# A change to a kernel

A Trainium2 kernel in raw Bass. Each change is traced through the code before it is run; then its result is given, and at the end why.

## The inputs

From the reference program:

~~~python
D_MODEL = 2048
BATCH = 1
SEQ = 256
DEPTH = 1
PLE_DIM = 256
ATTN_HEADS = 16
ATTN_KV_HEADS = 4
ATTN_HEAD_DIM = 64
ATTN_GROUP = ATTN_HEADS // ATTN_KV_HEADS
ATTN_Q_WIDTH = ATTN_HEADS * ATTN_HEAD_DIM
ATTN_KV_WIDTH = ATTN_KV_HEADS * ATTN_HEAD_DIM
WINDOW = 128
ATTN_BLOCK = 128
ROPE_THETA = 10000.0
HGRN_WIDTH = D_MODEL // 2
HGRN_EXPAND = 128
HGRN_HEADS = HGRN_WIDTH // HGRN_EXPAND
HGRN_DK = HGRN_EXPAND
HGRN_DV = HGRN_WIDTH // HGRN_HEADS
HGRN_CHUNK = 64
D_FF = ((8 * D_MODEL + 3 * 256 - 1) // (3 * 256)) * 256
RMS_EPS = 1e-6
IN_SIZES = (ATTN_Q_WIDTH, ATTN_KV_WIDTH, ATTN_KV_WIDTH,
            HGRN_HEADS * HGRN_DK, HGRN_HEADS * HGRN_DK, HGRN_HEADS * HGRN_DV, HGRN_HEADS * HGRN_DV,
            D_MODEL, D_MODEL)
IN_WIDTH = sum(IN_SIZES)
HEAD_DIM = 128
N_HEADS_A = 8
N_HEADS_B = 8
MIX_WIDTH = (N_HEADS_A + N_HEADS_B) * HEAD_DIM
KV_RANK = 256
IDX_HEADS = 16
IDX_DIM = 64
TOPK_MAX = 256
N_BUCKETS = 32
MAX_DISTANCE = 128
D_FF_2 = 5632
EPS = 1e-6
def setup_inputs(seed=0):
    out = dict(first_inputs(seed))
    for name, value in second_inputs(seed + 1).items():
        if name != "x":
            out[name + "_2"] = value
    return out
def setup_inputs(seed=0):
    import zlib
    import numpy as np
    out = dict(_drawn_inputs(seed))
    spreads = {}
    factors = {'hgrn_gnorm': 3.204,
     'g_mix_post': 3.331,
     'g_ffn_pre': 3.302,
     'g_ffn_post': 4.448,
     'g_ple_pre': 8.0,
     'g_ple_post': 4.571,
     'kv_norm_g_2': 8.0,
     'fgate_b_2': 64.0,
     'norm1_g_2': 5.098,
     'norm2_g_2': 8.0,
     'conv_b_2': 7.944,
     'final_g_2': 7.93}
    for name, (base, spread) in spreads.items():
        noise = np.random.default_rng([zlib.crc32(name.encode()), seed]).standard_normal(out[name].shape)
        drawn = base * np.exp(spread * noise) if base else spread * noise
        out[name] = __import__('jax').numpy.asarray(drawn.astype(out[name].dtype))
    for name, factor in factors.items():
        out[name] = (out[name] * factor).astype(out[name].dtype)
    return out
~~~

## The kernel

This version passes the check below. Parts that the changes do not touch are left out, as marked.

~~~python
from contextlib import ExitStack
import numpy as np
import concourse.bass as bass
from concourse import mybir
F32 = mybir.dt.float32
F32R = mybir.dt.float32r
U8 = mybir.dt.uint8
I32 = mybir.dt.int32
ALU = mybir.AluOpType
ACT = mybir.ActivationFunctionType
AX = mybir.AxisListType
P = 128
T = 256
D = 2048
NC = D // P
DFF = 5632
NF = DFF // P
UT = 8
UW = UT * P
RAW = 4
BT = 4
BW = BT * P
SPL = 6
LOOK = 5
# ... lines 25 to 32 stand in the diff
TOPK = 64
LEVELS = [64, 32, 16, 8, 4, 2, 1]
AQ, AK, AV, HQ, HF, HI, HG, GA, GB = 0, 1024, 1280, 1536, 2560, 3584, 4608, 5632, 7680
BQ0, BKV, BIQ, BIK, BIW, FQ, FK, FV, FB = 0, 1024, 1280, 2304, 2368, 2384, 3408, 4432, 5456
def columns(fields):
    at, out = 0, {}
    for name, n in fields:
        out[name] = (at, at + n)
        at += n
    return out, at
PCOL, NPRM = columns([
    ("g_mix_pre", 16), ("g_mix_post", 16), ("g_ffn_pre", 16), ("g_ffn_post", 16), ("g_ple_pre", 16),
    ("g_ple_post", 16), ("norm1", 16), ("norm2", 16), ("final", 16), ("kvg", 2), ("gnorm", 1),
    ("lb", 16), ("sinks", 16), ("fb", 1), ("cw", 3 * 88), ("cb", 88), ("t5", 8)])
CCOL, NCST = columns([
    ("ident", 128), ("ones", 256), ("sw", 384), ("causal", 384), ("reset", 256), ("eps", 1), ("freq", 1)])
def head_cols(base, h, half):
    return list(range(base + 64 * h + 32 * half, base + 64 * h + 32 * half + 32))
def block1_columns():
    def nat(base, i):
        return list(range(base + P * i, base + P * i + P))
    out = {}
    for half in range(2):
        out["k", half] = sum((head_cols(AK, j, half) for j in range(4)), [])
        for g in range(4):
            out["q", g, half] = sum((head_cols(AQ, 4 * j + g, half) for j in range(4)), [])
    for i in range(2):
        out["v", i] = nat(AV, i)
    for name, base, n in (("hq", HQ, 8), ("hf", HF, 8), ("hi", HI, 8), ("hg", HG, 8), ("ga", GA, 16), ("gb", GB, 16)):
        for i in range(n):
            out[name, i] = nat(base, i)
    return out
def block2_columns():
    def nat(base, i):
        return list(range(base + P * i, base + P * i + P))
    out = {}
    for name, base, n in (("aq", BQ0, 8), ("kv", BKV, 2), ("iq", BIQ, 8), ("bq", FQ, 8), ("bk", FK, 8), ("bv", FV, 8)):
        for i in range(n):
            out[name, i] = nat(base, i)
    m = [-1] * P
    m[0:64] = range(BIK, BIK + 64)
    m[64:80] = range(BIW, BIW + 16)
    m[96:104] = range(FB, FB + 8)
    out["misc",] = m
    return out
def tile_lists():
    def abreast(name, keys):
        return [(name, key, c) for c in range(NC) for key in keys]
    mix1 = abreast("w_in", [("k", 0), ("k", 1), ("v", 0)])
    keys = [("v", 1)]
    for g in range(4):
        keys += [("q", g, 0), ("q", g, 1)]
    for half in range(2):
        for name in ("hf", "hq", "hi"):
            keys += [(name, 4 * half + i) for i in range(4)]
    keys += [("ga", i) for i in range(16)]
    for key in keys:
        mix1 += [("w_in", key, c) for c in range(NC)]
    for f, part in ((0, range(8)), (1, range(8, NC))):
        for n in part:
            mix1 += [("w_attn_branch", n, c) for c in range(8)]
        for h in range(4 * f, 4 * f + 4):
            mix1 += [("w_in", ("hg", h), c) for c in range(NC)]
    for n in range(NC + 1):
        if n < NC:
            mix1 += [("w_in", ("gb", n), c) for c in range(NC)]
        if n:
            mix1 += [("w_hgrn_branch", n - 1, c) for c in range(8)]
    mix1 += abreast("w_out", range(3))
    for n in range(3, NC):
        mix1 += [("w_out", n, c) for c in range(NC)]
    def ffn(up, down):
        out, made = abreast(up, [0, NF, 1]) + [(up, NF + 1, c) for c in range(NC)], 2
        for a, b in PARTS:
            while made < min(b + 1, NF):
                out += [(up, made, c) for c in range(NC)]
                out += [(up, NF + made, c) for c in range(NC)]
                made += 1
            for n in range(NC):
                if (b, n) == (NF, 0):
# ... lines 113 to 122 left out
    keys = [("iq", i) for i in range(2, 8)] + [("kv", i) for i in range(2)] + [("aq", i) for i in range(8)]
# ... lines 124 to 132 left out
    for half in range(2):
        for n in range(NC):
            mix2 += [("w_o_2", n, 8 * half + c) for c in range(8)]
# ... lines 136 to 141 left out
        self.sem, self.items, self.count, self.seen = sem, [], 0, {}
# ... lines 143 to 174 left out
        self.ap, self.free, self.held = ap, [], False
class Ring:
# ... lines 177 to 190 left out
    def give(self, s, free):
        s.held, s.free = False, free
class Later:
    r = None
def program(nc, d, out):
    ctx = ExitStack()
    with ctx:
# ... lines 198 to 205 left out
        X = sb("X", [P, NC, T])
# ... lines 207 to 220 left out
        W = Ring([b[:, :] for b in banks[0:3]])
        S = [Slot(b[:, :]) for b in banks[3:8]]
        TMP = Ring([tmp_t[:, i, :] for i in range(3)])
        U = Ring([u_t[:, i, :] for i in range(NU)])
# ... lines 225 to 230 left out
        def col(name, i=0, rows=slice(0, P)):
            a = PCOL[name][0] + i
            return prm[rows, a:a + 1]
        def const(name, a=0, b=None, rows=slice(0, P)):
            lo_, hi_ = CCOL[name]
            return cst[rows, lo_ + a:(hi_ if b is None else lo_ + b)]
        ident = const("ident")
        ones = const("ones", 0, P)
        def load(queue, name, dst, src, *waits):
            s = sem(name)
            queue.dma(lambda e: e.dma_start(dst, src), s, *waits)
            return (s, 16)
        def tt(o, a, b, op):
            return lambda e: e.tensor_tensor(o, a, b, op)
# ... lines 245 to 263 left out
        def mm(o, l, r, start, stop):
            return lambda e: e.matmul(o, l, r, start=start, stop=stop, skip_group_check=True)
# ... lines 266 to 269 left out
        for name, n in phases:
            base = len(unit_src)
            unit_src += [(name, i) for i in range(units_of(n))]
            tile_batch += [(base * (UT // BT) + i // BT, i % BT) for i in range(n)]
# ... lines 274 to 278 left out
        def fetch_unit(u):
            name, i = unit_src[u]
            r = u % RAW
            src = d[name][i]
            state["fetch"] += 1
            sp.dma(lambda e: e.dma_start(raw[:, r, :], src), raw_sem[r],
                   lo_tok[(u - RAW + 1) * (UT // BT) - 1] if u >= RAW else None)
        def split_batch(b):
# ... lines 287 to 291 left out
            src = raw[:, u % RAW, part * BW:(part + 1) * BW]
            free = pe_done[b - SPL] if b >= SPL else None
            t = act(acp(hi[:, s, :], src), (raw_sem[u % RAW], 16 * (u // RAW + 1)), free)
            lo_tok[b] = dve(tt(lo[:, s, :], src, hi[:, s, :].bitcast(F32), ALU.subtract), t, free)
# ... lines 296 to 313 left out
        def next_tile():
# ... lines 315 to 322 left out
            part = slice(pos * P, (pos + 1) * P)
            return hi[:, b % SPL, part], lo[:, b % SPL, part], b, ends
        def groups(rhs, n, evicts, bks=None):
            bks = bks or [W.next() for _ in evicts]
            settle(lambda: all(b.free is not None for b in bks))
            toks = [None] * len(bks)
            for i in range(n):
                for k, bank in enumerate(bks):
# ... lines 331 to 333 left out
                    pe(mm(bank.ap, wh, ap, i == 0, False), lo_tok[u], t, bank.free if i == 0 else None, mark=False)
                    toks[k] = pe(mm(bank.ap[:, T:2 * T], wl, ap[:, 0:T], False, last), mark=last or ends)
                    if ends:
                        pe_done[u] = toks[k]
            for bank, tok, evict in zip(bks, toks, evicts):
# ... lines 339 to 343 left out
        def pause(n):
            for _ in range(n):
                yield
        def evict_to(bank, tok, o, free=None, r=None, scale=None):
# ... lines 348 to 353 left out
            TMP.give(s, [t])
# ... lines 355 to 364 left out
        def evict_u(bank, tok, r=None):
            while not U.has():
                yield
            u = U.take()
            t = yield from evict_to(bank, tok, u.ap, u.free, r)
            return u, t
        def split_to(dst, src, g, tok, free):
            h, l = dst[:, 0:T], dst[:, T:2 * T]
            if g is None:
                t = act(acp(h, src), tok, free)
                yield
                return dve(tt(l, src, h.bitcast(F32), ALU.subtract), t, free)
            t = act(fn_(h, src, ACT.Identity, scale=g), tok, free)
            yield
            return dve(stt(l, src, g, h.bitcast(F32), ALU.mult, ALU.subtract), t, free)
# ... lines 380 to 385 left out
        def split_bank(dst, src, bank, tok, free):
            h = dst[..., 0:T]
            t = act(acp(h, src), tok, free)
            yield
            t = dve(tt(dst[..., T:2 * T], src, h.bitcast(F32), ALU.subtract), t, free)
            bank.free = [t]
            return t
        class Squares:
            def __init__(self, n=NC):
                self.slot, self.tok, self.left, self.end = ACC.next(), None, n, None
            def add(self, src, tok):
                s = SQ.next()
                self.left -= 1
                t = act(fn_(s.ap, src, ACT.Square), tok, s.free)
# ... lines 400 to 408 left out
        def rms(squares, n, bank):
# ... lines 410 to 412 left out
            pe(mm(p, ones, squares.slot.ap, True, False), squares.tok, bank.free, mark=False)
            t = pe(mm(p, ones, s.ap, False, True), t)
# ... lines 415 to 427 left out
        def rms_later(squares, n, bank, holder):
            def go():
                while squares.left:
                    yield
                yield from pause(5)
# ... lines 433 to 438 left out
        def table(tok_list, tensor, base=0):
            def rhs(i):
                settle(lambda: tok_list[i] is not None)
                return tensor[:, base + i, :], tok_list[i]
# ... lines 443 to 480 left out
        a_qa = [[region(o_ + 512 * g + 256 * i, 256) for i in range(2)] for g in range(4)]
        a_ka = [region(o_ + 2048 + 256 * i, 256) for i in range(2)]
# ... lines 483 to 497 left out
        MAGIC = 12582912.0
        TWO_PI = 2.0 * np.pi
        c1 = 6.28125
        c2 = float(np.array([np.float32(TWO_PI - c1).view(np.uint32) & np.uint32(0xFFFFF000)], np.uint32).view(np.float32)[0])
        c3 = float(np.float32(TWO_PI - c1 - c2))
        def turn(dst, shift, t):
            t = dve(ts(nn, ang, float(np.float32(1.0 / TWO_PI)), shift, ALU.mult, ALU.add), t)
            t = dve(ts(nn, nn, MAGIC, None, ALU.add), t)
            t = dve(ts(nn, nn, -MAGIC, None, ALU.add), t)
            yield
            t = dve(stt(rr, nn, -c1, ang, ALU.mult, ALU.add), t)
            t = dve(stt(rr, nn, -c2, rr, ALU.mult, ALU.add), t)
            t = dve(stt(rr, nn, -c3, rr, ALU.mult, ALU.add), t)
            yield
            t = dve(ts(rr, rr, float(TWO_PI * shift), 3.1415925, ALU.add, ALU.min), t)
            t = dve(ts(rr, rr, -3.1415925, None, ALU.max), t)
            yield
            yield
            return act(fn_(dst, rr, ACT.Sin), t)
        rot = {}
        def rotation_side():
            yield from pause(6)
            t = dve(cp(pf, posi), t_pos)
            t = dve(ts(ang, pf, const("freq"), None, ALU.mult), t)
            yield
            t = yield from turn(a_sin, 0.0, t)
            yield
            rot["t"] = yield from turn(a_cos, 0.25, t)
            yield
            t_lvl.append(dve(cp(lvl[:, :, :].rearrange("p n t -> p (n t)"), lvl_f), t_lf))
        sides.append(rotation_side())
        sc = small
        lb0, lb1 = prm[:, PCOL["lb"][0]:PCOL["lb"][0] + 8], prm[:, PCOL["lb"][0] + 8:PCOL["lb"][1]]
        mx, e0, e1, lbs, oml = (sc[:, 8 * i:8 * i + 8] for i in range(5))
        lbt = {}
        def bounds_side():
            yield from pause(18)
            t = dve(tt(mx, lb0, lb1, ALU.max))
            ta = dve(tt(e0, lb0, mx, ALU.subtract), t)
            tb = dve(tt(e1, lb1, mx, ALU.subtract), t)
            yield
            yield
            ta = act(fn_(e0, e0, ACT.Exp), ta)
            tb = act(fn_(e1, e1, ACT.Exp), tb)
            yield
            t = dve(tt(e1, e0, e1, ALU.add), ta, tb)
            t = dve(lambda e: e.reciprocal(e1, e1), t)
            t = dve(tt(lbs, e0, e1, ALU.mult), t)
            lbt["t"] = dve(ts(oml, lbs, -1.0, 1.0, ALU.mult, ALU.add), t)
        sides.append(bounds_side())
        z = nc.dram_tensor("t5rows", [8, P, 512], F32, kind="Internal").ap()
        oh = a_oh[0:32, :]
        t5s = a_t5[0:8, :]
        t_oh = load(sp, "s_oh", oh, d["onehot"])
        t5c = prm[0:32, PCOL["t5"][0]:PCOL["t5"][1]]
        t5 = {}
        def table_side():
            yield from pause(5)
            t = pe(mm(S[4].ap[0:8, :], t5c, oh, True, True), t_oh, S[4].free)
            yield from pause(3)
            t = act(acp(t5s, S[4].ap[0:8, :]), t)
            S[4].free = [t]
            t5["z"] = load(pool, "s_z", z, t5s.unsqueeze(1).to_broadcast([8, P, 512]), t)
        sides.append(table_side())
        kv = {}
        def ev_rope(key, outs, i):
            def go(bank, tok):
                t = yield from evict_to(bank, tok, outs[i], None, pre)
                kv[key, i] = t
                if i == 0:
                    return
                a, b = outs
                while "t" not in rot:
                    yield
                while not U.has(4):
                    yield
                m = [U.take() for _ in range(4)]
                t1 = pool(tt(m[0].ap, b, a_sin, ALU.mult), t, kv[key, 0], m[0].free, rot["t"])
                t2 = pool(tt(m[1].ap, a, a_sin, ALU.mult), m[1].free)
                t3 = dve(tt(m[2].ap, a, a_cos, ALU.mult), t, m[2].free, rot["t"])
# ... lines 578 to 585 stand in the diff
            return go
        def turned(u, t, dst, bank, free, done):
            b = bank
            while b.held:
                yield
            b.held = True
            yield
            for k in range(2):
                t2 = pe(tr(b.ap[:, k * P:(k + 1) * P], u.ap[:, k * P:(k + 1) * P], ident), t, b.free)
            U.give(u, [t2])
            yield
            yield
            t3 = act(acp(dst, b.ap[:, 0:2 * P].rearrange("p (k n) -> p k n", k=2)), t2, free)
            b.free, b.held = [t3], False
            done(t3)
        def ev_turned(dst, r, free, done):
            def go(bank, tok):
                u, t = yield from evict_u(bank, tok, r)
                yield
                yield from turned(u, t, dst, S[4], free, done)
            return go
        def softmax(s_ap, H, tok, sc_, sink=None):
            st, nm, sm, es = (sc_[:, 2 * H * i:2 * H * i + 2 * H] for i in range(4))
            t1 = dve(lambda e: e.tensor_reduce(st[:, 0:H], s_ap[:, :, 0:P], AX.X, ALU.max), tok)
            t2 = dve(lambda e: e.tensor_reduce(st[:, H:2 * H], s_ap[:, :, P:3 * P], AX.X, ALU.max), tok)
            if sink is not None:
                sk = sink.unsqueeze(1).to_broadcast([P, 2, H])
                v = lambda a: a.rearrange("p (i h) -> p i h", i=2)
                t2 = dve(tt(v(st), v(st), sk, ALU.max), t1, t2)
# ... lines 615 to 621 stand in the diff
                    t5 = act(fn_(part, part, ACT.Exp, bias=nm[:, i * H + h:i * H + h + 1],
# ... lines 623 to 629 stand in the diff
            for i in range(2):
# ... lines 631 to 637 stand in the diff
                for i, c in enumerate((0, P, 2 * P)):
                    t = pe(tr(b.ap[:, i * P:(i + 1) * P], s_ap[:, h, c:c + P], ident), tok, b.free)
            yield
            yield
# ... lines 642 to 648 stand in the diff
        att_done = []
        def attention_side(w):
            sa, pa, bks = a_s[w], a_pt[w], S[2 * w:2 * w + 2]
# ... lines 652 to 667 stand in the diff
                    b.free = [t2]
                a = PCOL["sinks"][0] + 4 * j + 2 * gp
                t = yield from softmax(sa, 2, t2, small[:, 40 + 16 * w:56 + 16 * w], prm[:, a:a + 2])
                s_tok, t = yield from turn_probs(sa, pa, bks, t, pt_free)
                s_free = [s_tok]
                b = bks[0]
                v0, v1 = (a_vt[:, k, 64 * j:64 * j + 64] for k in range(2))
                for i in range(2):
                    o = b.ap[64 * i:64 * i + 64, 0:T]
                    pe(mm(o[:, 0:P], v0, pa[:, i, 0:P], True, True), t, b.free, kv["v", 0], kv["v", 1], mark=False)
                    pe(mm(o[:, P:T], v0, pa[:, i, P:2 * P], True, False), mark=False)
                    t2 = pe(mm(o[:, P:T], v1, pa[:, i, 2 * P:3 * P], False, True))
                pt_free = [t2]
                yield
                yield
                ya_tok[2 * j + gp] = t3 = yield from split_bank(HS[:, 2 * j + gp, :], b.ap[:, 0:T], b, t2, None)
            att_done.extend([t3, t2])
            att["left"] -= 1
        hh = [{n: a[:, 1024 * i:1024 * i + 1024] for i, n in enumerate(("q", "k", "b", "v"))} for a in hg_area]
        htok, hdone, h_on = {}, {}, {}
        def ev_hf(h):
            f, i = h // 4, h % 4
            def go(bank, tok):
                u, t = yield from evict_u(bank, tok, pre)
                yield
                while not t_lvl or "z" not in t5:
                    yield
                free = [t_lvl, t5["z"]]
                w = slice(T * i, T * i + T)
                k = hh[f]["k"][:, w]
                htok[h, "s"] = act(fn_(hh[f]["b"][:, w], u.ap, ACT.Sigmoid), t, free)
                tb = act(fn_(k, u.ap, ACT.Sigmoid, scale=-1.0), t)
                U.give(u, [tb])
                yield
                while "t" not in lbt:
                    yield
                htok[h, "k"] = dve(ts(k, k, oml[:, h:h + 1], None, ALU.mult), tb, lbt["t"])
            return go
        def ev_hq(h):
            f, i = h // 4, h % 4
            def go(bank, tok):
                u, t = yield from evict_u(bank, tok, pre)
                yield
                while not U.has():
                    yield
                s = U.take()
                ta = act(fn_(s.ap, u.ap, ACT.Sigmoid), t, s.free)
                yield
                q = hh[f]["q"][:, T * i:T * i + T]
                t = htok[h, "q"] = dve(stt(q, u.ap, float(P ** -0.5), s.ap, ALU.mult, ALU.mult), ta,
                                       [t_lvl, t5["z"]])
                U.give(u, [t])
                U.give(s, [t])
            return go
        def ev_hi(h):
            f, i = h // 4, h % 4
            v = hh[f]["v"].rearrange("p (t n) -> p t n", t=2)[:, :, i * P:(i + 1) * P]
            return ev_turned(v, pre, [t_lvl, t5["z"]], lambda t: htok.__setitem__((h, "v"), t))
        st4 = a_st.rearrange("p (n t) -> p n t", t=P)
        st01 = a_st01.rearrange("p (h t) -> p h t", h=4)
        stz = []
        stages = [128] + LEVELS + [0]
        def hgrn_side(f):
            A = hh[f]
            heads = range(4 * f, 4 * f + 4)
            while att["left"] or (f and "pv" not in hdone):
                yield
            if f == 0:
                stz.append(dve(lambda e: e.memset(a_st, 0.0), att_done))
            prior = [att_done, hdone.get("pv")]
            yield
            yield
            while not all((h, x) in htok for h in heads for x in ("s", "q", "k", "v")):
                yield
            for i, h in enumerate(heads):
                w = slice(T * i, T * i + T)
                t = act(fn_(a_arg[1][:, w], A["b"][:, w], ACT.Ln, scale=oml[:, h:h + 1], bias=lbs[:, h:h + 1]),
                        htok[h, "s"], lbt["t"], prior)
                if i % 2:
                    yield
            yield
            yield
            for i, h in enumerate(heads):
                w = slice(T * i, T * i + T)
# ... lines 752 to 762 left out
            def differences(n):
                m = stages[n]
                if m:
                    src = a_bf if m >= 64 else A["b"]
                    v = lambda a: a.rearrange("p (n w) -> p n w", w=2 * m)
                    mid = v(src)[:, :, m - 1:m].to_broadcast([P, 1024 // (2 * m), 2 * m])
                    at[n]["d"] = pool(tt(v(a_arg[n % 2]), v(src), mid, ALU.subtract), tb, arg_free[n % 2])
# ... lines 770 to 786 left out
            def sums(n):
# ... lines 788 to 791 left out
                if m == 128:
                    for i in range(4):
                        t = pe(mm(pair[0].ap[:, i * P:(i + 1) * P], left[:, T * i:T * i + P],
                                  right[:, T * i + P:T * i + T], True, True), tk, pair[0].free)
                elif m:
                    for i in range(8):
                        x = i * P
                        now_ = right[:, x:x + P].rearrange("p (n w) -> p n w", w=2 * m)[:, :, m:2 * m]
                        t = pe(mm(pair[0].ap[:, 64 * i:64 * i + 64], left[:, x:x + P], now_, True, True),
                               tk, pair[0].free)
                else:
                    for k, b in enumerate(pair):
                        for i in range(4):
                            x = (4 * k + i) * P
                            t = pe(mm(b.ap[:, i * P:(i + 1) * P], left[:, x:x + P], right[:, x:x + P], True, True),
# ... lines 807 to 809 left out
            def places(n):
# ... lines 811 to 819 left out
                if m:
# ... lines 821 to 823 left out
                    src = pair[0].ap.rearrange("p (i n w) -> p i n w", i=8, w=m)
                    at[n]["c"] = dve(lambda e: e.copy_predicated(o, mk, src), t, stz, t_lvl, prior, before)
# ... lines 826 to 840 left out
            t4 = at[-1]["c"]
            vt = A["v"].rearrange("p (t n) -> p t n", t=2)
            sqs = []
            for k in range(2):
                b = S[k]
                for i2 in range(2):
# ... lines 847 to 849 left out
                    pe(mm(o[:, 0:P], v0, st4[:, 2 * i, :], True, True), t4, b.free, toks, mark=False)
                    pe(mm(o[:, P:T], v0, st01[:, i, :], True, False), mark=False)
                    t = pe(mm(o[:, P:T], v1, st4[:, 2 * i + 1, :], False, True))
                sqs.append([t, b])
            b_free = [at[n]["d"] for n in range(len(stages) - 1)]
            hdone["pv"] = [t, t4, arg_free, qk_free, b_free]
            yield
            yield
            for k, (tk, b) in enumerate(sqs):
                oq = A["q"][:, 512 * k:512 * k + 512]
                sqb = A["b"][:, 512 * k:512 * k + 512]
                t5_ = act(acp(oq, b.ap), tk, qk_free)
                b.free = [t5_]
                sqs[k] = (act(fn_(sqb, oq, ACT.Square), t5_, b_free), sqb, oq)
                yield
            yield
            for k, (t5_, sqb, oq) in enumerate(sqs):
                b = S[2 + k]
                sqs[k] = (pe(mm(b.ap, ones, sqb, True, True), t5_, b.free), sqb, oq)
# ... lines 869 to 887 left out
        def ev_hg(h):
            def go(bank, tok):
                u, t = yield from evict_u(bank, tok, pre)
                yield
                while not U.has():
                    yield
                s = U.take()
# ... lines 895 to 901 left out
                U.give(s, [t])
                yield
                yh_tok[h] = yield from split_to(HS[:, 8 + h, :], u.ap, None, t, None)
                U.give(u, [yh_tok[h]])
# ... lines 906 to 913 left out
        def ev_v(i):
            return ev_turned(a_vt[:, :, i * P:(i + 1) * P], pre, None, lambda t: kv.__setitem__(("v", i), t))
        groups(xrhs, NC, [ev_rope("k", a_ka, 0), ev_rope("k", a_ka, 1), ev_v(0)])
# ... lines 917 to 921 left out
        for g in range(4):
            for i in range(2):
                group(xrhs, NC, ev_rope(("q", g), a_qa[g], i))
# ... lines 925 to 938 left out
        def ev_wa(n):
            def go(bank, tok):
                u, t = yield from evict_u(bank, tok)
                ga_tok[n] = t = dve(tt(X[:, n, :], X[:, n, :], u.ap, ALU.mult), t, ga_tok[n])
                U.give(u, [t])
# ... lines 944 to 946 left out
        def ev_wb(n):
            def go(bank, tok):
# ... lines 949 to 953 left out
                U.give(g, [t])
                m_tok[n] = dve(tt(X[:, n, :], X[:, n, :], u.ap, ALU.add), t, ga_tok[n])
                U.give(u, [m_tok[n]])
# ... lines 957 to 987 left out
        def proj(n, slot, bank):
            for k in range(2):
                o = bank.ap[:, T * k:T * k + T]
                for c in range(2):
                    wh, wl, u, ends = next_tile()
                    h, l = HS[:, slot + c, 0:T], HS[:, slot + c, T:2 * T]
                    pe(mm(o, wh, h, c == 0, False), lo_tok[u], p_tok, bank.free, mark=False)
                    pe(mm(o, wh, l, False, False), mark=False)
                    t = pe(mm(o, wl, h, False, c == 1))
                    if ends:
                        pe_done[u] = t
            def evict():
                yield from pause(3 + n % 8 // 2)
# ... lines 1001 to 1005 left out
        Y = region(0, NC * T).rearrange("p (c t) -> p c t", c=NC)
        y_tok = [None] * NC
        def ev_post(n, gname, squares, free):
            def go(bank, tok):
                t = yield from evict_to(bank, tok, Y[:, n, :], free)
                t2 = squares.add(Y[:, n, :], t)
                yield
                y_tok[n] = dve(ts(Y[:, n, :], Y[:, n, :], col(gname, n), None, ALU.mult), t2)
            return go
        def add_post(squares, gnext, xs_free, x_tok, filler):
# ... lines 1016 to 1020 left out
            def produce():
                for c in range(NC + 2):
# ... lines 1023 to 1026 left out
                    if c > 1:
                        h, l = XS[:, c - 2, 0:T], XS[:, c - 2, T:2 * T]
                        toks[c - 2] = dve(stt(l, X[:, c - 2, :], col(gnext, c - 2), h.bitcast(F32),
                                              ALU.mult, ALU.subtract), part[c - 2], xs_free)
# ... lines 1031 to 1095 left out
        def gated(u, t, keep):
            while not U.has():
                yield
            s = U.take()
            t2 = act(fn_(s.ap, u.ap, ACT.Sigmoid), t, s.free)
            yield
            t = dve(tt(u.ap, u.ap, s.ap, ALU.mult), t2)
            U.give(s, [t])
            keep["u"], keep["t"] = u, t
        def times_gate(v, t, keep, slot, free, hs_tok):
# ... lines 1106 to 1109 left out
            U.give(u, [t])
# ... lines 1111 to 1113 left out
            U.give(v, [t])
# ... lines 1115 to 1126 left out
        def down1(n, pi):
            def go(bank, tok):
# ... lines 1129 to 1133 left out
                U.give(u, [t])
# ... lines 1135 to 1149 left out
        def ev_ple(n, free):
            def go(bank, tok):
# ... lines 1152 to 1158 left out
                U.give(u, [t])
# ... lines 1160 to 1196 left out
        def ev_misc(bank, tok):
# ... lines 1198 to 1201 left out
            rows = slice(96, 104)
            while not U.has(2):
                yield
            u, v = U.take(), U.take()
            zz, aa = u.ap[rows, :], v.ap[rows, :]
            t = dve(ts(zz, b_misc[rows, :], col("fb", 0, rows), None, ALU.add), t, u.free, v.free)
            t1 = dve(ts(aa, zz, -1.0, None, ALU.mult), t)
            t1 = dve(tt(aa, aa, zz, ALU.min), t1)
            t = dve(ts(zz, zz, 0.0, None, ALU.min), t1)
            yield from pause(2)
            t1 = act(fn_(aa, aa, ACT.Exp), t1)
            yield from pause(2)
            t1 = dve(ts(aa, aa, 1.0, None, ALU.add), t1)
            yield from pause(2)
            t1 = act(fn_(aa, aa, ACT.Ln), t1)
            yield from pause(2)
            t = dve(tt(zz, zz, aa, ALU.subtract), t, t1)
            t = dve(lambda e: e.tensor_tensor_scan(b_misc[rows, :], const("ones", 0, T, rows), zz, 0.0,
                                                   ALU.mult, ALU.subtract), t)
            U.give(u, [t])
            U.give(v, [t])
# ... lines 1223 to 1230 left out
            for k in range(2):
                t2 = pe(tr(b.ap[:, k * P:(k + 1) * P], b_misc[:, k * P:(k + 1) * P], ident), t, b.free)
            yield
            yield
            for k in range(2):
                dve(ts(b_wi[:, 16 * k:16 * k + 16], b.ap[:, k * P + 64:k * P + 80], 0.03125, None, ALU.mult), t2)
                t3 = dve(ts(b_cum8[k], b.ap[:, k * P + 96:k * P + 104], -1.0, None, ALU.mult), ar_free)
            b.free, b.held = [t3], False
            mt["wi"] = t3
        def ev_plain(key, o, free, scale=None, r=pre3):
            def go(bank, tok):
                plain[key] = yield from evict_to(bank, tok, o, free, r, scale)
            return go
        def ev_wait(key, o, wait, free, scale=None):
            def go(bank, tok):
                while wait not in mt:
                    yield
                plain[key] = yield from evict_to(bank, tok, o, mt[wait], pre3, scale)
            return go
        kvs = Squares(2)
        def ev_kv(i):
            def go(bank, tok):
                t = yield from evict_to(bank, tok, b_c[:, i, :], ar_free, pre3)
                kvs.add(b_c[:, i, :], t)
                plain["kv", i] = t
                if i == 0:
                    return
                yield
                b = S[4]
                while b.held:
                    yield
                b.held = True
                r = yield from rms(kvs, T, b)
                for k in range(2):
                    t2 = dve(stt(b_c[:, k, :], b_c[:, k, :], col("kvg", k), r.ap, ALU.mult, ALU.mult),
                             r.tok, plain["kv", k], kvs.end[1])
                mt["c"] = t2
                yield
                yield
                for k in range(2):
                    for q in range(2):
                        t3 = pe(tr(b.ap[:, (2 * q + k) * P:(2 * q + k + 1) * P],
                                   b_c[:, k, q * P:(q + 1) * P], ident), t2, b.free)
                yield
                yield
                t4 = act(acp(b_ct, b.ap.rearrange("p (q r) -> p q r", q=2)), t3, ar_free)
                b.free, b.held = [t4], False
                mt["ct"] = t4
            return go
        aq_tok = [None] * 8
        def ev_aq(i):
            def go(bank, tok):
                u, t = yield from evict_u(bank, tok, pre3)
                yield
                aq_tok[i] = yield from split_to(HS[:, 8 + i, :], u.ap, None, t, last)
                U.give(u, [aq_tok[i]])
            return go
        def index_side():
            while not all(k in mt for k in ("ki", "wi")):
                yield
            t_acc = [ar_free, ar_free]
            relu_free = [ar_free, ar_free]
            at = {}
            for x in range(18):
                h = x - 2
                if h >= 0:
                    rl = b_rl[h % 2]
                    for i in range(2):
                        part = slice(P * i, P * i + P * (i + 1))
                        wi = b_wi[:, 16 * i + h:16 * i + h + 1]
                        if h == 0:
                            t_acc[i] = dve(ts(b_sc[:, part], rl[:, part], wi, None, ALU.mult), at[h], t_acc[i],
                                           mt["wi"])
                        else:
                            t_acc[i] = dve(stt(b_sc[:, part], rl[:, part], wi, b_sc[:, part], ALU.mult, ALU.add),
                                           at[h], t_acc[i])
                    relu_free[h % 2] = list(t_acc)
                h = x - 1
                if 0 <= h < 16:
                    b = S[h % 4]
                    at[h] = act(fn_(b_rl[h % 2], b.ap[:, 0:3 * P], ACT.Relu), at[h], relu_free[h % 2])
                    b.free = [at[h]]
                h = x
                if h < 16:
                    c, rows = h // 2, slice(64 * (h % 2), 64 * (h % 2) + 64)
                    while ("iq", c) not in plain:
                        yield
                    b = S[h % 4]
                    for (q0, kn, o) in ((0, P, 0), (P, 2 * P, P)):
# ... lines 1320 to 1327 stand in the diff
            for n in range(TOPK // 8):
                a, o = b_w[n % 2], b_w[(n + 1) % 2]
                tm = []
                for i in range(2):
                    part = slice(P * i, P * i + P * (i + 1))
                    m8 = b_max[:, 8 * i:8 * i + 8]
                    tm.append(dve(lambda e, m8=m8, a=a, part=part: e.max(m8, a[:, part]), prev[i], ar_free))
                for i in range(2):
                    part = slice(P * i, P * i + P * (i + 1))
# ... lines 1337 to 1344 stand in the diff
        def bias_load(h, free):
            s = sem(f"s_bias{h}")
            dst = b_bias[h % 2]
            for i in range(2):
                src = bass.AP(tensor=z.tensor, offset=h * P * 512 + 255 - P * i, ap=[[511, P], [1, P * (i + 1)]])
                o = dst[:, P * i:P * i + P * (i + 1)]
                pool.dma(lambda e, o=o, src=src: e.dma_start(o, src), s, t5["z"], free)
            return (s, 32)
        def dsa_side(w):
            while not all(k in mt for k in ("sel", "c", "ct")):
                yield
            sc_ = small[:, 40 + 16 * w:56 + 16 * w]
            sa, pa, b = b_s[w], b_pt[w], S[2 * w]
            bt = bias_load(w, [mt["sel"]])
            s_free, pt_free = [], []
            for h in range(w, 8, 2):
                while ("ql", h, 1) not in plain:
                    yield
                for (q0, kn, o) in ((0, P, 0), (P, 2 * P, P)):
                    for k in range(2):
                        t = pe(mm(b.ap[:, o:o + kn], b_ql[:, 2 * h + k, q0:q0 + P], b_c[:, k, 0:kn],
                                  k == 0, k == 1), plain["ql", h, 0], plain["ql", h, 1], mt["c"], b.free)
                yield
                yield
                t = dve(stt(sa[:, 0, :], b.ap[:, 0:3 * P], float(P ** -0.5), b_bias[w], ALU.mult, ALU.add),
                        t, bt, s_free)
                b.free = [t]
                if h + 2 < 8:
                    bt = bias_load(h + 2, t)
                t = dve(tt(sa[:, 0, :], sa[:, 0, :], b_sel, ALU.add), t)
                t = yield from softmax(sa, 1, t, sc_)
                s_tok, t = yield from turn_probs(sa, pa, [b], t, pt_free)
                s_free = [s_tok]
                b2 = S[2 * w + 1]
                for k in range(2):
                    o = b2.ap[:, T * k:T * k + T]
                    c0, c1_ = (b_ct[:, q, k * P:(k + 1) * P] for q in range(2))
                    pe(mm(o[:, 0:P], c0, pa[:, 0, 0:P], True, True), t, mt["ct"], b2.free, mark=False)
                    pe(mm(o[:, P:T], c0, pa[:, 0, P:2 * P], True, False), mark=False)
                    t2 = pe(mm(o[:, P:T], c1_, pa[:, 0, 2 * P:3 * P], False, True))
                pt_free = [t2]
                yield
                yield
                while "uk" not in mt:
                    yield
                ol_tok[h] = yield from split_bank(HS[:, 2 * h:2 * h + 2, :], b2.ap.rearrange("p (k t) -> p k t", k=2),
                                                  b2, t2, mt["uk"])
            mt["dsa", w] = [ol_tok[h], t2]
        mix_tok = [None] * 16
        def ev_uv(h):
            def go(bank, tok):
                u, t = yield from evict_u(bank, tok)
                yield
                mix_tok[h] = yield from split_to(HS[:, h, :], u.ap, None, t, tok)
                U.give(u, [mix_tok[h]])
            return go
        def fox_side(w):
            sa, pa, b = f_s[w], f_pt[w], S[w]
            sc_ = small[:, 40 + 8 * w:48 + 8 * w]
            while not (("dsa", 0) in mt and ("dsa", 1) in mt):
                yield
            dsa = [mt["dsa", 0], mt["dsa", 1]]
            s_free, pt_free = dsa, dsa
            yield from pause(4 * w)
            for h in range(w, 8, 4):
                while ("bv", h) not in plain:
                    yield
                for (q0, kn, o) in ((0, P, 0), (P, 2 * P, P)):
                    pe(mm(b.ap[:, o:o + kn], b_bq[:, h, q0:q0 + P], b_bk[:, h, 0:kn], True, False),
                       plain["bq", h], plain["bk", h], b.free, mark=False)
                    t = pe(mm(b.ap[:, o:o + kn], ident[96:104, 96 + h:97 + h].to_broadcast([8, P]),
                              b_misc[96:104, 0:kn], False, True), mt["ncum"])
                yield
                yield
                for i in range(2):
                    part = slice(P * i, P * i + P * (i + 1))
                    t2 = dve(stt(sa[:, 0, part], b.ap[:, part], b_cum8[i][:, h:h + 1],
                                 const("causal")[:, part], ALU.add, ALU.add), t, s_free, mt["wi"])
                b.free = [t2]
                t = yield from softmax(sa, 1, t2, sc_)
# ... lines 1425 to 1428 left out
                pe(mm(o[:, 0:P], v0, pa[:, 0, 0:P], True, True), t, plain["bv", h], b.free, mark=False)
                pe(mm(o[:, P:T], v0, pa[:, 0, P:2 * P], True, False), mark=False)
                t2 = pe(mm(o[:, P:T], v1, pa[:, 0, 2 * P:3 * P], False, True))
                pt_free = [t2]
# ... lines 1433 to 1436 left out
                mix_tok[8 + h] = yield from split_bank(HS[:, 8 + h, :], o, b, t2, mt["uv"])
            mt["fox", w] = [mix_tok[8 + h], t2]
# ... lines 1439 to 1480 left out
        def ev_o1(n):
            def go(bank, tok):
# ... lines 1483 to 1485 left out
                U.give(u, [t])
# ... lines 1487 to 1498 left out
        def conv(bank, tok, j):
            u, t = yield from evict_u(bank, tok, pre4)
            yield
            while not U.has():
                yield
            v = U.take()
# ... lines 1505 to 1509 left out
            U.give(u, [t])
# ... lines 1511 to 1523 left out
        def down2(n, pi):
            def go(bank, tok):
                u, t = yield from evict_u(bank, tok)
                x_tok[n] = t = dve(tt(X[:, n, :], X[:, n, :], u.ap, ALU.add), t, x_tok[n])
                U.give(u, [t])
# ... lines 1529 to 1539 left out
        before = [r.tok, x_tok, [mt["fox", w] for w in range(4)], xs_tok]
        for q in range(8):
# ... lines 1542 to 1545 left out
            c = slice(2 * q, 2 * q + 2)
# ... lines 1547 to 1565 left out
def constants():
# ... lines 1567 to 1579 left out
    half = np.arange(32, dtype=np.float32)
    freq = np.float32(10000.0) ** (-half / np.float32(32))
# ... lines 1582 to 1622 left out
def kernel(**inputs):
# ... lines 1624 to 1637 left out
    for name, src in (("g_mix_pre", "g_mix_pre"), ("g_mix_post", "g_mix_post"), ("g_ffn_pre", "g_ffn_pre"),
# ... lines 1639 to 1641 left out
        put(name, chunked(a[src][0]))
# ... lines 1643 to 1649 left out
    arrays.update(prm=prm, cst=constants(), lvl=level_masks(), onehot=bucket_rows(),
                  x=feature_major(a["x"][0]), p=feature_major(a["p"][0, 0]),
                  positions=np.ascontiguousarray(a["positions"]))
# ... lines 1653 to 1661 left out
~~~

## The check

Each version is built for the chip and then run in the instruction-level simulator with its race detector on. The run must end, and the outputs must be finite and agree with the reference within bounds. A version can fail by a data race, a semaphore race, a deadlock, NaN or inf, wrong values, a read of memory that it has not written, or a refusal by the build. The simulator fills memory that was never written with NaN and refuses most reads of bytes that still belong to an earlier tile.

## Change 1, to the kernel above

~~~diff
--- before.py
+++ after.py
@@ -25,8 +25,9 @@
 NU = 8
 PARTS = [(0, 15), (15, 30), (30, 44)]
 EPS = 1e-6
-GAP = [1, 1, 2, 3]
+GAP = [[2, 2, 3, 2], [3, 3, 4, 2]]
 AHEAD = 6
+IXA, IXB = 2, 2
 NEG = -1e30
 TAKEN = -3e38
 CUT = -2e38
@@ -578,8 +579,14 @@
                 t4 = dve(tt(m[3].ap, b, a_cos, ALU.mult), m[3].free)
                 yield
                 yield
-                t5_ = dve(tt(a, m[2].ap, m[0].ap, ALU.subtract), t1, t3, t2)
-                t6 = dve(tt(b, m[3].ap, m[1].ap, ALU.add), t4)
+                for j in range(4):
+                    src, base = slice(32 * j, 32 * j + 32), 64 * (j % 2)
+                    t5_ = dve(tt(outs[j // 2][base:base + 32, :], m[2].ap[src, :], m[0].ap[src, :], ALU.subtract),
+                              t1, t2, t3, t4)
+                    t6 = dve(tt(outs[j // 2][base + 32:base + 64, :], m[3].ap[src, :], m[1].ap[src, :], ALU.add),
+                             t1, t2, t3, t4)
+                    if j == 1:
+                        yield
                 for x in m:
                     U.give(x, [t6])
                 kv[key] = [t5_, t6]
@@ -615,7 +622,7 @@
             t3 = dve(ts(nm, st, -1.0, None, ALU.mult), t1, t2)
             if sink is not None:
                 t4 = dve(tt(v(es), v(nm), sk, ALU.add), t3)
-            yield from pause(H + GAP[0])
+            yield from pause(GAP[H - 1][0])
             for h in range(H):
                 for i in range(2):
                     part = s_ap[:, h, P * i:P * i + P * (i + 1)]
@@ -623,7 +630,7 @@
                                  accum=sm[:, i * H + h:i * H + h + 1]), t3)
             if sink is not None:
                 t5 = act(fn_(es, es, ACT.Exp), t4)
-            yield from pause(H + GAP[1])
+            yield from pause(GAP[H - 1][1])
             if sink is not None:
                 t5 = dve(tt(sm, sm, es, ALU.add), t5)
             t6 = dve(lambda e: e.reciprocal(sm, sm), t5)
@@ -631,7 +638,7 @@
                 w = P * (i + 1)
                 part = s_ap[:, :, P * i:P * i + w]
                 t7 = dve(tt(part, part, sm[:, i * H:i * H + H].unsqueeze(2).to_broadcast([P, H, w]), ALU.mult), t6)
-            yield from pause(H + GAP[2])
+            yield from pause(GAP[H - 1][2])
             return t7
         def turn_probs(s_ap, pt_ap, bks, tok, free):
             for h, b in enumerate(bks):
@@ -642,7 +649,7 @@
             for h, b in enumerate(bks):
                 t2 = act(acp(pt_ap[:, h, :], b.ap[:, 0:3 * P]), t, free)
                 b.free = [t2]
-            yield from pause(GAP[3])
+            yield from pause(GAP[len(bks) - 1][3])
             return t, t2
         ya_tok, yh_tok = [None] * 8, [None] * 8
         att = {"left": 2}
@@ -652,16 +659,15 @@
             pt_free, s_free = [], []
             for x in range(w, 8, 2):
                 gp, j = x // 4, x % 4
-                rows = slice(32 * j, 32 * j + 32)
+                rows = slice(64 * (j % 2), 64 * (j % 2) + 64)
                 while not all(k in kv for k in (("q", 2 * gp), ("q", 2 * gp + 1), "k", ("v", 0), ("v", 1))):
                     yield
                 yield from pause(8 if x == 1 else 1)
                 for i, b in enumerate(bks):
                     g = 2 * gp + i
                     for (q0, kn, o) in ((0, P, 0), (P, 2 * P, P)):
-                        for half in range(2):
-                            t = pe(mm(b.ap[:, o:o + kn], a_qa[g][half][rows, q0:q0 + P], a_ka[half][rows, 0:kn],
-                                      half == 0, half == 1), kv["q", g], kv["k"], b.free)
+                        t = pe(mm(b.ap[:, o:o + kn], a_qa[g][j // 2][rows, q0:q0 + P], a_ka[j // 2][rows, 0:kn],
+                                  True, True), kv["q", g], kv["k"], b.free)
                 yield from pause(3)
                 for i, b in enumerate(bks):
                     t2 = dve(stt(sa[:, i, :], b.ap[:, 0:3 * P], 0.125, const("sw"), ALU.mult, ALU.add), t, s_free)
@@ -1320,8 +1326,7 @@
                         at[h] = pe(mm(b.ap[:, o:o + kn], b_iq[rows, c, q0:q0 + P], b_ki[rows, 0:kn], True, True),
                                    plain["iq", c], mt["ki"], b.free)
                     mt["iq_pe"] = at[h]
-                yield
-                yield
+                yield from pause(IXA)
             mt["iq_read"] = [mt["iq_pe"]]
             t = dve(tt(b_w[0], b_sc, const("causal"), ALU.add), t_acc, ar_free)
             prev = [t, t]
@@ -1337,8 +1342,7 @@
                     m8 = b_max[:, 8 * i:8 * i + 8]
                     prev[i] = dve(lambda e, m8=m8, a=a, o=o, part=part: e.match_replace(
                         o[:, part], m8, a[:, part], TAKEN), tm[i], ar_free)
-                yield
-                yield
+                yield from pause(IXB)
             t = dve(ts(b_sel, b_w[0], CUT, NEG, ALU.is_gt, ALU.mult), prev)
             mt["sel"] = dve(tt(b_sel, b_sel, const("causal"), ALU.add), t)
         ol_tok = [None] * 8
~~~

### Trace

1. The hunks in the order of the diff.
   - Constants: `GAP` becomes two lists of four; `IXA, IXB = 2, 2` are new module names.
   - `ev_rope`: two 128-row DVE writes into `a`, `b` become eight 32-row writes into `outs[j // 2]`, all waiting on t1..t4, with a `yield` after j == 1. It touches `a_qa`, `a_ka` and four U slots.
   - `softmax`: three pauses take their lengths from `GAP[H - 1]`.
   - `turn_probs`: its last pause is `GAP[len(bks) - 1][3]`.
   - `attention_side`: `rows` is 64 high; each score block is one matmul with start and stop True. Banks S[0..3].
   - `index_side`: two yield pairs become `pause(IXA)` and `pause(IXB)`.

2. Pauses. Old lengths were H + GAP: for H=1, 2, 2, 3; for H=2, 3, 3, 4. The new rows start `[2, 2, 3` and `[3, 3, 4`, so softmax is unchanged. The last pause goes from 3 to 2 in both rows. H is 2 in `softmax(sa, 2, ...)` and 1 in `softmax(sa, 1, ...)`; `bks` is two slots in attention and `[b]` in the dsa side, so the indices are 0 or 1. The call on the fox side is left out. `pause(2)` yields twice, as before. Could the shorter pause expose a race? It only moves the place where the PV matmuls enter the PE queue; their first matmul takes `t`, the last `act(acp(pt_ap...))` of `turn_probs`, plus `b.free` and the `kv["v", ..]` tokens. The copies are on ACT, whose queue is strict FIFO, so the second copy's token covers the first. For `bks[0]`, `b.free = [t2]` is the copy that emptied it. Order comes from tokens, not from the pause.

3. Layout of the rotated halves. `block1_columns` fills tile ("q", g, half) from `head_cols(AQ, 4 * j + g, half)` for j = 0..3, so rows 32j..32j+31 of `a` are the first half of head 4j+g and of `b` the second. K uses head j likewise.
   - j=0: src 0:32, base 0: outs[0] rows 0:32 and 32:64.
   - j=1: src 32:64, base 64: outs[0] rows 64:96 and 96:128.
   - j=2: src 64:96, base 0: outs[1] rows 0:32 and 32:64.
   - j=3: src 96:128, base 64: outs[1] rows 64:96 and 96:128.

   All 256 rows are written once. First half is `m[2] - m[0]` = a·cos − b·sin; second is `m[3] + m[1]` = b·cos + a·sin. Those are the old formulas. The reader takes `[j // 2]` at `64 * (j % 2)`: for j=3, outs[1] rows 64:128, matching the writer.

4. Do the in-place writes destroy unread rows? At j=0 the second write fills rows 32:64 of `a`, which held head 1's first half. The inputs now are only m[0..3], already formed from a and b. The four producers are t1, t2 on Pool and t3, t4 on DVE; every new write waits on all four. So the write-after-read on a and b and the read-after-write on m, including DVE after DVE, are covered by `t1, t2, t3, t4`. That wait matters: the old first write did not name t4, but t4 reads only `b` and that write touched only `a`; the new j=2 and j=3 subtractions do touch `b`.

5. Publishing and releasing. `kv[key] = [t5_, t6]` holds the tokens of j=3, and `U.give(x, [t6])` the last one. Do j=0..2 remain open? All eight are on DVE, a strict FIFO by the Trainium skill's page on TensorE, and t6 is the newest engine instruction among them; its increment comes at completion. Earlier instructions have finished by then, m[0] and m[2] reads included. The `yield` lets another DVE instruction come between; it cannot get an m slot, since `give` comes after the loop. A consumer cannot pass early, since `kv[key]` is set only after j=3.

6. Could the extra yield starve U? The four slots are taken together after `U.has(4)`, and the body waits for no further slot while holding them. The extra step ends without any condition, so no hold-and-wait is added. Matmuls wait only on tokens of instructions already issued, so no cycle appears there.

7. Legality of the eight operations. Each has 32 partitions starting at 0, 32, 64 or 96. The Trainium skill's VectorE page compares the start partitions of the SBUF inputs; here both are 32j, so the quadrant-mismatch hang and its refusal do not apply. The output starts elsewhere: j=1 reads at 32 and writes at 64 and 96. The page's held rule treats input and output start quadrants separately and sets no equality between them; a mismatch with the preceding instruction's only delays a start. Free size stays 256 and the destinations are the same tensors with the same dtype.

8. Score matmuls. K=64 at base 0 or 64 in both operands; `index_side` already uses `rows = slice(64 * (h % 2), ...)` for such operands. lhsT is [64,128], rhs [64,128] or [64,256], output columns 0:128 and 128:384 of one 512-column bank. First trip, w=0, x=0: j=0, gp=0, rows 0:64, g=0 into S[0] and g=1 into S[1]. Middle, x=4: j=0, gp=1, g=2 and 3. Last, w=1, x=7: j=3, gp=1, outs[1] rows 64:128, into S[2], S[3]. The sum over 64 dims equals the two old 32-sums.

9. Does the second start=True in a bank harm the first block? It clears written-bits, not data, and nothing accumulates on block 0 after it. Could two row tiles hit one bank together? w=0 has only j = 0, 2, hence rows 0:64; w=1 only j = 1, 3, hence rows 64:128, in different banks. Later full-height transposes into the same bank follow the softmax token, which follows the `dve(stt(...))` read of the scores. `t` is the last PE matmul, MATMULs complete in order, so it covers both banks.

10. Removed waits: the dropped second matmul carried the same `kv["q", g], kv["k"], b.free` as the kept one. Names: `j`, `src`, `base` are local to `go`, whose printed lines use none of them afterwards. `IXA` and `IXB` are defined beside `AHEAD`.

11. Weighing. No fault was found. The riskiest new access is the write of `outs[...]` over rows whose old contents were another head's half; `t1, t2, t3, t4` closes it. The remaining doubt is a builder rule about output partitions shifted against inputs, which nothing printed shows. The version should pass.

Verdict before the run: it passes the check (chance of passing: 88 in 100).

### Result

The version passed the check.

## Why change 1 passed

A near version failed with a data race:

~~~text
RaceCondition: Serialization hazard (Pool instruction with Q7 core 0 reading SBUF partitions 32-47 then Pool instruction with Q7 core 2 reading SBUF partitions 32-47): the earlier instruction is Pool instruction #25 and engine Pool is only synchronized with Pool instructions through #23 when the current instruction issues; two Q7 cores both reading, or both writing, the same 16 SBUF partitions at the same time can corrupt data and hang the Pool engine (seen on trn2 hardware). Make the Pool engine wait for the earlier instruction's completion before it issues the current one.
Earlier instruction:
[cut]
~~~

From that version to this one:

~~~diff
--- before.py
+++ after.py
@@ -584,8 +584,10 @@
                     t5_ = dve(tt(outs[j // 2][base:base + 32, :], m[2].ap[src, :], m[0].ap[src, :], ALU.subtract),
                               t1, t2, t3, t4)
-                    t6 = pool(tt(outs[j // 2][base + 32:base + 64, :], m[3].ap[src, :], m[1].ap[src, :], ALU.add),
-                              t1, t2, t3, t4)
+                    t6 = dve(tt(outs[j // 2][base + 32:base + 64, :], m[3].ap[src, :], m[1].ap[src, :], ALU.add),
+                             t1, t2, t3, t4)
+                    if j == 1:
+                        yield
                 for x in m:
-                    U.give(x, [t5_, t6])
+                    U.give(x, [t6])
                 kv[key] = [t5_, t6]
             return go
~~~

The place that could most easily have broken is the shifted write in `ev_rope`: eight 32-row operations whose inputs start at `32 * j` and whose outputs start at `base` or `base + 32`. In this version both `t5_` and `t6` go to `dve`, and each waits on `t1, t2, t3, t4`, so the in-place writes to `a` and `b` follow all four products.

The near version issued the second of each pair as `t6 = pool(tt(...))`. For a Pool compute instruction the Q7 cores are counted from the operand's start partition. With `src` starting at 32, core 0 reads partitions 32-47; an instruction starting at partition 0 reads those with core 2. The message names that pair: core 0 on 32-47, then core 2 on 32-47, with Pool synchronized only through #23 while the earlier one is #25. The earlier matches the `j` = 1 `t6` addition, whose `src` is rows 32:64 and which is the only printed Pool instruction with inputs starting at 32; the later starts at partition 0 and reaches past row 47, as a full-height Pool `tt` does. The message's cut leaves both unnamed.

The rule is the message's: two cores must not read, or both write, the same 16 partitions without a completion wait. Putting `t6` on `dve` removes the shifted Pool instructions. The remaining Pool products in this function, `t1` and `t2`, take full-height operands.

The trace in hindsight. The forecast was right. Steps 3 to 5 and 7 decided it: the row map, the wait on all four products, the DVE order behind the last token, and equal input quadrants. The trace treated the eight operations as DVE work and did not consider what the engine choice avoids; the near version shows that as the sharpest risk of the hunk. The doubt in step 11 about output partitions shifted against inputs is settled for the build and the simulator; a chip run is not run. Step 2 leaves the fox-side `turn_probs` call, which is left out, unexamined.

To carry over. When a full-height elementwise operation is cut into partition slices, check which engine each slice runs on: on Pool, a slice and another operand that covers the same 16 partitions from a different start partition put different Q7 cores on them, and where both read or both write those partitions, the two instructions need a completion wait or an explicit drain between them.
